# A change to a kernel

A Trainium2 kernel in Tile. Each change is traced through the code before it is run; then its result is given, and at the end why.

## The inputs

From the reference program:

~~~python
D_MODEL = 1024
BATCH = 1
SEQ = 512
DEPTH = 1
CHUNK = 64
Q_BLOCK = 128
SB_HEADS = 8
SB_HEAD_DIM = 64
SB_WIDTH = SB_HEADS * SB_HEAD_DIM
HG_HEADS = 4
HG_HEAD_DIM = 128
HG_WIDTH = HG_HEADS * HG_HEAD_DIM
N_BRANCH = 2
D_FF = 4 * D_MODEL
IN_COLS = 3 * SB_WIDTH + 4 * HG_WIDTH + N_BRANCH * D_MODEL
EPS = 1e-6
DEPTH_2 = 2
GRID_W = 64
CTX_LEN = 256
N_MIXERS = 2
N_A = (DEPTH_2 + 1) // 2
N_B = DEPTH_2 // 2
MLA_HEADS = 8
QK_NOPE = 128
QK_ROPE = 64
V_DIM = 128
QK_DIM = QK_NOPE + QK_ROPE
Q_LORA = 384
KV_LORA = 256
ROPE_THETA = 10000.0
GM_CHUNK = 128
GM_GROUPS = 8
GM_HALF = 2 * D_MODEL
GM_GROUP_DIM = GM_HALF // GM_GROUPS
FFN_HIDDEN = 4 * D_MODEL
N_MOD = 6
_drawn_inputs = setup_inputs
def setup_inputs(seed=0):
    out = dict(first_inputs(seed))
    for name, value in second_inputs(seed + 1).items():
        if name != "x":
            out[name + "_2"] = value
    return out
def setup_inputs(seed=0):
    import zlib
    import numpy as np
    out = dict(_drawn_inputs(seed))
    spreads = {}
    factors = {'b_gate': 6.064,
     'lb_logits': 2.766,
     'hg_norm_g': 3.349,
     'ctx_2': 4.913,
     'norm_mix_g_2': 3.259,
     'mla_q_a_norm_2': 8.0,
     'mla_kv_a_norm_2': 8.0,
     'mla_q_norm_2': 8.0,
     'mla_k_norm_2': 8.0,
     'gm_ln_g_2': 5.454,
     'gm_ln_b_2': 24.207,
     'gm_bs_2': 5.698,
     'norm_ffn_g_2': 4.561}
    for name, (base, spread) in spreads.items():
        noise = np.random.default_rng([zlib.crc32(name.encode()), seed]).standard_normal(out[name].shape)
        drawn = base * np.exp(spread * noise) if base else spread * noise
        out[name] = __import__('jax').numpy.asarray(drawn.astype(out[name].dtype))
    for name, factor in factors.items():
        out[name] = (out[name] * factor).astype(out[name].dtype)
    return out
~~~

## The kernel

This version passes the check below. Parts that the changes do not touch are left out, as marked.

~~~python
from contextlib import ExitStack, contextmanager
import numpy as np
import concourse.bass as bass
import concourse.tile as tile
from concourse import mybir
F32 = mybir.dt.float32
F32R = mybir.dt.float32r
BF16 = mybir.dt.bfloat16
U8 = mybir.dt.uint8
U32 = mybir.dt.uint32
I32 = mybir.dt.int32
AF = mybir.ActivationFunctionType
ALU = mybir.AluOpType
AX = mybir.AxisListType
PSUM = bass.MemoryType.PSUM
T = 512
TC = 256
EPS = 1e-6
ORDER = """
H0f0 S0f1 S0f2 S0f0 S0a S0z0 S0t0 S0z1 S0z2 S0t1 S0t2 S0z3 S0z4 S0t3 S0v0 H0f1 H0f2 S0t4 H0f3 S1f2 H0a H0c S1f1
S0z5 S0z6 H0b H0d H0e H0l7 H0l4 H0l1 S1f0 H0l5 H0l2 S0t5 S0t6 H0l0 H0l6 H0l3 S0z7 H0o H0p H0r S0t7 S0v1 S1a S1z0
S1t0 S1z1 S1t1 S1z2 S1t2 S1z3 S1t3 S1z4 S1z5 S1v0 S1t4 S1t5 H2f2 S1z6 S1z7 S2f0 S1t6 S2f1 S1t7 S2f2 S1v1 S2a
S2z0 S2t0 S3f1 S2z1 H1f1 S2z2 S2z3 S2t1 S2t2 S2t3 H1f0 S2z4 S2z5 S2v0 S2t4 S2t5 S2z6 S3f0 S2z7 H3f3 S2t6 H1f2
S2t7 H1f3 H1a H1c S2v1 H1b H1d H1e H1l7 S3f2 S3a H1l3 H2f3 S3z0 H1l2 S3t0 S3z1 H1l4 H1l6 S3z2 H3f0 H1l0 S3t1
S3t2 S3z3 S3t3 S3z4 S3v0 H1l5 S3z5 S3t4 H1l1 S3t5 S3z6 S3t6 H2f1 H1o H1p B4 S3z7 S3t7 H2f0 H2a H1r H2c H2b H2d
H2e H2l7 H2l4 S3v1 H3f2 A0 B5 H2l6 G0 H2l1 A1 H3f1 G1 H2l5 H3a H2l0 H2l3 H2l2 H3c H3b H3d H3e H3l3 H3l2 H3l7 A2
H3l1 H3l0 G2 H3l4 A3 H3l6 G3 H3l5 H3o A6 H2o A4 H2p G4 H3p H2r A5 G5 G6 B0 H3r M0 B7 A7 G7 B1 B3 M1 B2 M2 M3 M4
B6 M5 M6 M7
"""
TAGS = dict(sb=6, hg=16, gate=7)
LATER = (15, 32, 14, 26, 7, 26, 8, 29, 8, 40, 10, 31, 14, 40, 5, 29)
ADA = ((2, 2, 3, 4, 5, 6, 8, 8, 9, 9, 10, 11, 12, 13, 14, 15, 18, 19, 20, 21, 22, 23, 25, 26, 27, 28, 29, 30, 31, 32, 33, 34, 36, 37, 38, 39, 40, 41, 42, 43, 44, 45, 46, 47, 48, 50, 51, 51), (9, 11, 13, 15, 17, 19, 21, 23, 25, 27, 29, 31, 33, 35, 37, 39, 41, 43, 45, 47, 49, 51, 53, 55))
WARM = 9
FAST = (True, True)
MIXED = ("m0 m1 m2 p0 m3 p1 m4 p2 m5 p3 m6 m7", "m0 m1 p0 m2 p1 m3 m4 p2 m5 p3 m6 m7")
HALF = (slice(0, TC), slice(TC, T))
LEVELS = (64, 32, 16, 8, 4, 2, 1)
COLS = (
    ("g1", 8), ("bg", 16), ("lba", 4), ("lbb", 4), ("hgg", 4), ("g2", 8), ("gf", 8),
    ("ab0", 48), ("ab1", 48), ("nm0", 8), ("nm1", 8), ("nf0", 8), ("nf1", 8),
    ("qan", 3), ("kvan", 2), ("qnn", 1), ("qnp", 1), ("knn", 1), ("knp", 1), ("lng", 16), ("lnb", 16),
)
COL = {}
# ... lines 44 to 47 left out
NCOL = _at
def cut(rs, c):
    return [(h[:, c], l[:, c]) for h, l in rs]
BANKS = dict(k="P", K="PO", q="P", Q="P", v="PO", t="O", a="O", w="P")
BEGIN = "a0 a1 z0 k0 k1 a2 k2 z2 q0 q1 z1 q2 n0 q3 v0 n1 Q2 Q0 K0 v1 K2 v2"
UNITS = ("s0 t0 s1 m0 v0* t1 v1* m1 v2* v3* p0 t2 v4* v5* K1* Q1* p1 o0 o1 o2 p2 o3",
         "t0 s0 k0 s1 t1 m0 m1 k1 t2 p0 p1 o4 k2 o5 p2",
         "s0 s1 t0 t1 n0 q0 m0 t2 q1 m1 p0 p1 p2 q2 q3",
         "t0 s0 s1 m0 m1 Q2 t1 Q0 w0 p0 K0 t2 K2 w1 p1 p2 n1 w2")
MAN = ""
TAIL = "t0 t1 t2 p0 p1 p2 w3"
ENG = dict(scale="P", kr="DP", kp="DP", pt="D", v="D", k="D", cos="P")
CTX = (20, 22, 25, 26, 27, 28, 30)
class Kernel:
    def __init__(self, ctx, tc, aps, tap=None):
        self.ctx, self.tc, self.nc, self.a = ctx, tc, tc.nc, aps
        self.tap = tap or (lambda *x: None)
    def S(self, n=T, dt=F32, name="t"):
        return self.sp.tile([128, n], dt, tag="s", name=name)
    def H(self, name="t"):
        return self.hp.tile([128, TC], F32, tag="h", name=name)
    def F(self, n=T, dt=F32, name="f", tag="f"):
        return self.fp.tile([128, n], dt, tag=tag, name=name, bufs=self.tags.get(tag))
    def P(self, name="ps"):
        return self.pp.tile([128, 512], F32, tag="ps", name=name)
    def O(self, name="po"):
        return self.pp.tile([128, 512], F32, tag="po", name=name)
    def Q(self, name="pq", tag="pq"):
        return self.pq.tile([128, 512], F32, tag=tag, name=name, bufs=self.banks[tag])
    @contextmanager
    def phase(self, name, banks, **tags):
        tc = self.tc
        with tc.tile_pool(name=f"f{name}", bufs=1, reuse_waits="tile") as self.fp, ExitStack() as es:
            self.tags, self.banks = tags, banks
            self.pq = es.enter_context(tc.tile_pool(name=f"q{name}", bufs=1, space=PSUM, reuse_waits="tile"))
            yield
    def col(self, name, i=0):
        c = COL[name] + i
        return self.cols[:, c:c + 1]
    def tt(self, out, a, b, op, eng=None):
        return (eng or self.nc.vector).tensor_tensor(out=out, in0=a, in1=b, op=op)
    def stt(self, out, a, s, b, op0, op1, eng=None):
        (eng or self.nc.vector).scalar_tensor_tensor(out=out, in0=a, scalar=s, in1=b, op0=op0, op1=op1)
    def act(self, out, x, func, scale=1.0, bias=0.0, **k):
        self.nc.scalar.activation(out=out, in_=x, func=func, scale=scale, bias=bias, **k)
    def split_into(self, hi, lo, x, gain=None, eng=None):
        nc = self.nc
        if gain is None:
            nc.scalar.copy(hi, x)
            self.tt(lo, x, hi.bitcast(F32), ALU.subtract, eng)
        else:
            self.act(hi, x, AF.Copy, scale=gain)
            self.stt(lo, x, gain, hi.bitcast(F32), ALU.mult, ALU.subtract)
    def split(self, x, gain=None, n=T, tag=None, eng=None):
        if tag is None:
            hi, lo = self.S(n, F32R, "hi"), self.S(n, F32R, "lo")
        else:
            hi, lo = self.F(n, F32R, "hi", tag), self.F(n, F32R, "lo", tag)
        self.split_into(hi, lo, x, gain, eng)
        return hi, lo
    def wraw(self, src):
        n = src.shape[-1]
        raw = self.wp.tile([128, 1024], F32, tag="wr", name="wr")[:, :n]
        self.last_load = self.nc.sync.dma_start(raw, src)
        return raw
    def wload(self, src):
        n = src.shape[-1]
        raw = self.wraw(src)
        hi = self.wp.tile([128, 1024], F32R, tag="wh", name="wh")[:, :n]
        lo = self.wp.tile([128, 1024], F32R, tag="wl", name="wl")[:, :n]
        self.split_into(hi, lo, raw)
        return hi, lo
    def wkeep(self, src, wide=False):
        raw, out = self.wraw(src), []
        if wide:
            return self.wsplit(self.split(raw, n=1024, tag="big"), 8)
        for i in range(2):
            w = self.split(raw[:, 512 * i:512 * i + 512], tag="f")
            out += self.wsplit(w, 4)
        return out
    def wsplit(self, w, k, c=128):
        hi, lo = w
        return [(hi[:, i * c:(i + 1) * c], lo[:, i * c:(i + 1) * c]) for i in range(k)]
    def mm3(self, out, ls, rs, start=True, stop=True, **k):
        n = len(ls)
        for i, ((lh, ll), (rh, rl)) in enumerate(zip(ls, rs)):
            for j, (l, r) in enumerate(((lh, rh), (lh, rl), (ll, rh))):
                self.nc.tensor.matmul(out, l, r, start=start and i == j == 0, stop=stop and i == n - 1 and j == 2, **k)
                self.tick(out.shape[-1])
    def region(self):
        self.due, self.open = [], self.tc.manual_schedule(engines={mybir.EngineType.PE})
        self.open.__enter__()
    def region_end(self):
        while self.due:
            self.due.pop(0)[1]()
        self.open.__exit__(None, None, None)
        self.due = self.open = None
    def later(self, n, f):
        self.due.append([n, f])
    def tick(self, n):
        if self.due:
            for d in self.due:
                d[0] -= n / 256
            for d in [d for d in self.due if d[0] <= 0]:
                self.due.remove(d)
                d[1]()
    def soon(self):
        return self.tc.high_priority(offset=400)
    def mm(self, out, l, r, start=True, stop=True):
        self.nc.tensor.matmul(out, l, r, start=start, stop=stop)
    def recip(self, out, x):
        self.nc.vector.reciprocal(out=out, in_=x)
    class Sum:
        def __init__(self, k, n=T, gains=None):
            self.k, self.n, self.gains, self.acc = k, n, gains, []
        def add(self, x, m=None):
# ... lines 164 to 176 left out
        def half(self, x, z, m):
            k, g = self.k, self.gains
            sq = k.H("sq")
            k.act(sq, x[:, HALF[z]], AF.Square)
            a = [y[:, HALF[z]] for y in self.acc]
            k.tt(a[0], a[0], sq, ALU.add)
            if g is not None:
                k.stt(a[1], sq, g[:, m, 1:2], a[1], ALU.mult, ALU.add)
        def collect(self, out, z):
            k, n = self.k, len(self.acc)
            for i, x in enumerate(self.acc):
                for t in range(2):
                    c = slice(TC * z + 128 * t, TC * z + 128 * t + 128)
                    r = k.ones[:, 0:2] if n == 1 else k.sel[:, 2 * i:2 * i + 2]
                    k.mm(out[:, 2 * t:2 * t + 2], x[:, c], r, i == t == 0, i == n - 1 and t == 1)
    def small(self, n=8, dt=F32, name="c"):
        return self.cp.tile([128, 16], dt, tag="c", name=name)[:, :n]
    def sums(self, acc, n=T, bank=None):
        ps = (bank or self.P)()
        for t in range(n // 128):
            self.mm(ps[:, 2 * t:2 * t + 2], acc[:, 128 * t:128 * t + 128], self.ones[:, 0:2])
        return ps[:, :n // 64]
    def rsqrt(self, out, x, d):
        v = self.nc.vector
        a = self.small(16, name="ra")[:, :x.shape[1]]
        v.tensor_scalar(out=a, in0=x, scalar1=1.0 / d, scalar2=EPS, op0=ALU.mult, op1=ALU.add)
        self.newton(out, a)
    def newton(self, out, a):
        b = self.small(16, name="rb")[:, :a.shape[1]]
        self.nc.vector.tensor_scalar(out=out.bitcast(I32), in0=a.bitcast(I32), scalar1=-0.5, scalar2=1597463007.0,
                                     op0=ALU.mult, op1=ALU.add)
        for _ in range(3):
            self.tt(b, out, out, ALU.mult)
            self.stt(b, b, -0.5, a, ALU.mult, ALU.mult)
            self.stt(out, b, 1.5, out, ALU.add, ALU.mult)
    def diag(self, c, n=T, i=0):
        k = n // 128
        d = self.S(n, name="diag")
        return d, self.tt(d.rearrange("p (k c) -> p k c", c=128), self.ident[:, None, :].to_broadcast([128, k, 128]),
                          c.rearrange("p (k two) -> p k two", two=2)[:, :, i:i + 1].to_broadcast([128, k, 128]), ALU.mult)
    def spread_diag(self, d, bank=None):
        ps, n = (bank or self.P)(), d.shape[-1]
        self.mm(ps[:, :n], self.ones, d)
        return ps[:, :n]
    def spread(self, c, n=T, bank=None, i=0):
        return self.spread_diag(self.diag(c, n, i)[0], bank)
    def rstd(self, acc, d, n=T, bank=None):
        c = self.small()[:, :n // 64]
        self.rsqrt(c, self.sums(acc, n, bank), d)
        return self.spread(c, n, bank)
    def mod_gain(self, norm, m, which):
        o = self.kp.tile([128, 8], F32, tag=f"mg{self.uid}", name="mg")
        self.uid += 1
        sc = m[:, 8 * which:8 * which + 8]
        c = COL[norm]
        self.stt(o, sc, 1.0, self.cols[:, c:c + 8], ALU.add, ALU.mult)
        return o
    def first(self, ps, ws, xs):
        for c in HALF:
            todo = [(i, x, p, w) for i, x in enumerate(cut(xs, c)) for p, w in zip(ps, ws)]
            for i, x, p, w in sorted(todo, key=lambda t: ps.index(t[2])) if c is HALF[1] else todo:
                self.mm3(p[:, c], w[i:i + 1], [x], i == 0, i == len(xs) - 1)
        self.region_end()
    def down(self, srcs, rs, bank, residual, sums, done, whole=4, begun={}, wide=False):
        for m in range(whole):
            ps = begun[m][0] if m in begun else bank()
# ... lines 243 to 265 left out
                def norm(z=z, cols=cols, when=when):
                    with self.soon():
                        sums.collect(cols, z)
                        then = done(z, cols)
                        def spread():
                            with self.soon():
                                r = self.spread(then[0], TC, self.P, then[2])
                            then[1](r)
                        self.later(when[2 * z + 1], spread)
                self.later(when[2 * z], norm)
    def renorm(self, norm, m, which):
        state = []
        def done(z, cols):
            if not state:
                self.xs = [(self.S(T, F32R, "hl"), self.S(T, F32R, "hl")) for _ in range(8)]
                state.append(self.mod_gain(norm, m, which + 1))
            c = self.small()[:, :4]
            self.rsqrt(c, cols[:, :4], 1024)
            return (c, lambda r: self.modulate(self.xs, self.x, r, state[0], m[:, 8 * which:8 * which + 8], HALF[z]), 0)
        return done
    def modulate(self, out, xs, r, gains, shifts, c):
        for k in range(8):
            t = self.H("mod")
            self.stt(t, xs[k][:, c], gains[:, k:k + 1], r, ALU.mult, ALU.mult)
            hi, lo = (x[:, c] for x in out[k])
            if k % 2:
                self.act(t, t, AF.Identity, bias=shifts[:, k:k + 1])
                self.nc.scalar.copy(hi, t)
                self.tt(lo, t, hi.bitcast(F32), ALU.subtract, self.nc.gpsimd)
            else:
                self.act(hi, t, AF.Identity, bias=shifts[:, k:k + 1])
                self.stt(lo, t, shifts[:, k:k + 1], hi.bitcast(F32), ALU.add, ALU.subtract)
    def context(self):
        nc, a, mc = self.nc, self.a, self.m[2]
        cx, sc = [], self.Sum(self, TC)
# ... lines 301 to 307 left out
        xc = [(self.F(TC, F32R, "hl", "xc"), self.F(TC, F32R, "hl", "xc")) for _ in range(8)]
        self.modulate(xc, cx, r, self.mod_gain("nm0", mc, 1), mc[:, 0:8], slice(0, TC))
        yield
        hi, lo, pe = self.S(T, F32R, "ckv"), self.S(T, F32R, "ckv"), self.S(name="pe")
        raw, ss = [], self.Sum(self, TC)
        for i in range(2):
            ps = self.P()[:, :TC]
            self.mm3(ps, self.wsplit(self.wload(a["wkv_a"][i]), 8), xc)
            ss.add(ps)
            t = self.H("ckv")
            self.act(t, ps, AF.Copy, scale=self.col("kvan", i))
            raw.append(t)
            yield
        ps = self.P()[:, :TC]
        self.mm3(ps, self.wsplit(self.wload(a["wkv_a"][2]), 8), xc)
        self.act(pe[:, TC:], ps, AF.Square)
        self.act(pe[:, :TC], ps, AF.Copy, scale=self.col("knp"))
        yield
        r = self.rstd(ss.acc[0], 256, TC)
        c = []
        for i in range(2):
            self.tt(raw[i], raw[i], r, ALU.mult)
            self.split_into(hi[:, HALF[i]], lo[:, HALF[i]], raw[i])
            c.append((hi[:, HALF[i]], lo[:, HALF[i]]))
        self.ctx_kv = c, pe[:, :TC], pe[:, TC:]
    def ada_begin(self):
        nc, a = self.nc, self.a
        self.sc = []
        for i in range(2):
            t = self.F(1024, F32, "silu", "silu")
            nc.sync.dma_start(t, a["cc"][i:i + 1, :].to_broadcast([128, 1024]))
            for j in range(2):
# ... lines 340 to 344 left out
        self.silu = self.dp.tile([1, 1024], F32, tag="silu", name="silu")
        nc.sync.dma_start(self.silu, self.sc[0][0:1, :])
    def ada_again(self):
        self.sc = [self.F(1024, F32, "silu", "silu")]
        self.nc.sync.dma_start(self.sc[0], self.silu.to_broadcast([128, 1024]))
    def ada(self, layer, lo, hi):
        nc = self.nc
        for n in range(lo, hi):
            w = self.wp.tile([128, 1024], F32, tag="wr", name="ada")
# ... lines 354 to 359 left out
                d = self.F(1024, BF16, "adaj", "adaj")
                nc.vector.scalar_tensor_tensor(out=d, in0=w, scalar=1.0, in1=s, op0=ALU.mult, op1=ALU.mult,
                                               accum_out=m[:, n:n + 1])
        c = COL[f"ab{layer}"]
        for m in ([self.m[0]] if layer == 0 else [self.m[1]]):
            self.tt(m[:, lo:hi], m[:, lo:hi], self.cols[:, c + lo:c + hi], ALU.add)
        if layer == 0 and lo < 16:
            h = min(hi, 16)
            self.tt(self.m[2][:, lo:h], self.m[2][:, lo:h], self.cols[:, c + lo:c + h], ALU.add)
    def block_sums(self, xs, eng=None):
        B = [[] for _ in range(7)]
        a0, a1 = HALF
        add, sub = ALU.add, ALU.subtract
        def step(k):
            x, y = (self.S(name="bx") for _ in range(2))
            for z, (h, l) in ((x, xs[k]), (y, xs[k + 4])):
                self.tt(z, h.bitcast(F32), l.bitcast(F32), add, eng)
            out = [(self.F(TC, F32R, "bh", "cb"), self.F(TC, F32R, "bl", "cb")) for _ in range(3)]
            out.append(tuple(z[:, a1] for z in xs[k]))
            t, u = (self.S(name="bt") for _ in range(2))
            t1, t2, t3, t4 = t[:, a0], t[:, a1], u[:, a0], u[:, a1]
            for i, (d, p, q) in enumerate(((t1, x[:, a1], x[:, a0]), (t2, y[:, a1], t1), (t3, y[:, a1], x[:, a1]))):
                self.tt(d, p, q, sub, eng)
                self.split_into(*out[i], d)
            self.tt(t4, y[:, a0], t2, sub, eng)
            for i, b in enumerate((tuple(z[:, a0] for z in xs[k]), tuple(z[:, a0] for z in xs[k + 4]),
                                   tuple(z[:, a1] for z in xs[k + 4]), out[3], *out[:3])):
                B[i].append(b)
            return lambda: self.split_into(*out[3], t4)
        return B, step
    def seven(self, w, w_next, B, eng):
        nc = self.nc
        r0, r1 = self.wraw(w), self.wraw(w_next)
        lo, hi = slice(0, 512), slice(512, 1024)
        a11, a12, a21, a22 = r0[:, lo], r0[:, hi], r1[:, lo], r1[:, hi]
        add, sub = ALU.add, ALU.subtract
        a0, a1 = HALF
        s3, s1, s2, s4 = (self.S(name="ws") for _ in range(4))
        def pair(*parts):
            h, l = (self.wp.tile([128, 1024], F32R, tag=t, name=t) for t in ("wh", "wl"))
            for i, p in enumerate(parts):
                c = slice(512 * i, 512 * i + 512)
                self.split_into(h[:, c], l[:, c], p)
            return [self.wsplit((h[:, 512 * i:512 * i + 512], l[:, 512 * i:512 * i + 512]), 4) for i in range(len(parts))]
        self.tt(s3, a11, a21, sub, eng)
        self.tt(s1, a21, a22, add, eng)
        self.tt(s2, s1, a11, sub, eng)
        self.tt(s4, a12, s2, sub, eng)
        y, x = self.O(), self.P()
        w11, w3 = pair(a11, s3)
        w1, w2 = pair(s1, s2)
        w12, w22 = pair(a12, a22)
        w4, = pair(s4)
        p, s, v = self.H("p1"), self.S(name="p57"), self.H("u2")
        u = [self.S(name="u") for _ in range(2)]
        k = dict(skip_group_check=True)
        self.mm3(x[:, a0], w11, B[0], True, True)
        nc.scalar.copy(p, x[:, a0])
        self.mm3(y[:, a1], w3, B[6], True, False)
        self.mm3(y[:, a0], w1, B[4], False, True)
        nc.scalar.copy(s, y)
        self.mm3(x[:, a1], w2, B[5], False, True, **k)
        self.tt(v, x[:, a1], p, add)
        self.tt(u[1][:, a1], s[:, a0], s[:, a1], add)
        self.tt(u[1][:, a1], u[1][:, a1], v, add)
        self.mm3(x[:, a0], w12, B[1], False, True, **k)
        nc.scalar.copy(u[0][:, a0], x[:, a0])
        self.mm3(y[:, a1], w22, B[3], False, False, **k)
        self.tt(u[1][:, a0], y[:, a1], v, add)
        self.mm3(y[:, a0], w4, B[2], False, True, **k)
        self.tt(u[0][:, a1], y[:, a0], v, add)
        return u
    def mlp(self, w1, w2, xs, residual, scale=None, extra=None, down=None, begin=None, fast=None):
        step = [0]
        count, start = begin or (3, lambda ps, ws: self.first(ps, ws, xs))
        def tick():
            if extra:
                extra(step[0])
                step[0] += 1
        def ff1(g, between=None):
            r = []
            for j in range(8):
                if g == j == 0:
                    begun = [self.Q() for _ in range(count)]
                    start(begun, [self.wsplit(self.wload(w1[i]), 8) for i in range(count)])
                if g == 0 and j < count:
                    ps = begun[j]
                else:
                    w = self.wload(w1[g * 8 + j])
                    ps = self.O() if j % 2 else self.P()
                    self.mm3(ps, self.wsplit(w, 8), xs)
                t = self.F(name="relu", tag="relu")
                if scale is None:
                    self.nc.vector.tensor_scalar(out=t, in0=ps, scalar1=0.0, scalar2=None, op0=ALU.max)
                else:
                    self.stt(t, ps, 0.0, scale, ALU.max, ALU.mult)
                self.act(t, t, AF.Square)
                r.append(self.split(t, tag="f"))
                if between:
                    between(j)
                tick()
            return r
        def ff2(g, acts, tiles=range(8)):
            if g == 3 and down:
                self.down([[w2[g * 8 + m]] for m in range(8)], acts, self.Q, residual, *down)
                return
            for m in tiles:
                w = self.wload(w2[g * 8 + m])
                ps = self.Q()
                self.mm3(ps, self.wsplit(w, 8), acts)
                x = residual(m, ps, slice(0, T))
                if g == 3:
                    self.nc.sync.dma_start(self.a["out"][m], x)
                tick()
        def ff1_fast(g, j, r):
            u = self.seven(w1[g * 8 + j], w1[g * 8 + j + 4], B, fast)
            for i in (1, 0):
                self.stt(u[i], u[i], 0.0, u[i], ALU.max, ALU.mult)
                r[j + 4 * i] = self.split(u[i], tag="f")
                tick()
        if fast:
            B, sums = self.block_sums(xs)
            late = []
            acts = ff1(0, lambda j: late.append(sums(j - 3)) if 3 <= j < 7 else None)
            for f in late:
                f()
            for g in range(3):
                nx = [None] * 8
                for what in (MIXED[0] if g == 0 else MIXED[1]).split():
                    i = int(what[1])
                    if what[0] == "p":
                        ff1_fast(g + 1, i, nx)
                    else:
                        ff2(g, acts, (i,))
                acts = nx
            ff2(3, acts)
            return
        acts = ff1(0)
        for g in range(4):
            nx = ff1(g + 1) if g < 3 else None
            ff2(g, acts)
            acts = nx
    def run(self):
        nc, tc, ctx, a = self.nc, self.tc, self.ctx, self.a
        self.uid, self.edge, self.due = 0, 0, None
        self.kp = kp = ctx.enter_context(tc.tile_pool(name="const", bufs=1))
        self.wp = ctx.enter_context(tc.tile_pool(name="w", bufs=3))
        self.sp = ctx.enter_context(tc.tile_pool(name="s", bufs=30))
        self.cp = ctx.enter_context(tc.tile_pool(name="c", bufs=12))
        self.dp = ctx.enter_context(tc.tile_pool(name="d", bufs=1, space=bass.MemoryType.DRAM))
        self.pp = ctx.enter_context(tc.tile_pool(name="ps", bufs=2, space=PSUM))
        self.cols = kp.tile([128, NCOL], F32, tag="cols", name="cols")
        self.ones = kp.tile([128, 128], F32, tag="ones", name="ones")
        nc.vector.memset(self.ones, 1.0)
        self.eps = kp.tile([128, 1], F32, tag="eps", name="eps")
        nc.vector.memset(self.eps, EPS)
        self.ident = kp.tile([128, 128], F32, tag="ident", name="ident")
        self.sel = kp.tile([128, 8], F32, tag="sel", name="sel")
        self.m = m0, m1, mc = [kp.tile([128, 48], F32, tag=f"m{i}", name="m") for i in range(3)]
        with self.phase("a", dict(wT=3, o=1), xs=16, qv=8, hm=2, rs=1, lb=1, **TAGS):
            self.mixer_one()
        self.hp = ctx.enter_context(tc.tile_pool(name="h", bufs=6))
        with self.phase("b", dict(pq=4), f=32, relu=2, silu=2, adaj=1, cx=8, xc=16):
            self.mlp_one()
        with self.phase("c", dict(pl=2, pc=1, o=1), cs=2, pe0=1, kd=1, ckv0=4, v=13, qpe=4, qn=5, k=16, pt=4,
                        pr=4, sm=6, rq=2):
            self.mla(m0, mc)
        with self.phase("d", dict(pq=4), f=32, relu=3, cb=24, silu=1, adaj=1):
            self.mla_out(m0)
            self.tap("x2", self.x)
            self.modulated_mlp(0, m0)
        self.tap("x3", self.x)
        with self.phase("e", dict(pq=4), f=40, big=3, st=4, mv=1, b=2, silu=1, adaj=1):
            self.gmlp(m1)
        self.tap("x4", self.x)
        with self.phase("f", dict(pq=4), f=32, relu=4, cb=24):
            self.modulated_mlp(1, m1)
    def mlp_one(self):
        nc, a, h = self.nc, self.a, self.x
        xs, r2 = self.xs, self.S(name="rstd")
        self.tap("h", h)
        def norm():
            c = self.small()
            with self.soon():
                self.rsqrt(c, self.sums(self.ss.acc[0], T, self.O), 1024)
                d = self.diag(c)
                self.norm_end = d[1].ins
            def spread():
                with self.soon():
                    nc.scalar.copy(r2, self.spread_diag(d[0], self.O))
            self.later(44, spread)
        def start(ps, ws):
            self.region()
            self.later(26, norm)
            for k in range(8):
                for p, w in zip(ps, ws):
                    self.mm3(p, w[k:k + 1], xs[k:k + 1], k == 0, k == 7)
            self.region_end()
        self.ada_begin()
        g2 = self.kp.tile([128, 16], F32, tag="g2", name="g2").rearrange("p (k two) -> p k two", two=2)
        nc.vector.memset(g2[:, :, 0:1], 1.0)
        gf = self.cols[:, COL["gf"]:COL["gf"] + 8].unsqueeze(2)
        self.tt(g2[:, :, 1:2], gf, gf, ALU.mult)
        m0 = self.m[0]
        def residual(m, ps, c):
            self.tt(h[m][:, c], h[m][:, c], ps, ALU.add)
            return h[m]
        ctx = self.context()
        def extra(i):
            for n in range(48):
                if ADA[0][n] == i:
                    with self.tc.issue_after(self.norm_end):
                        self.ada(0, n, n + 1)
            if i in CTX:
                next(ctx, None)
        self.c1 = self.kp.tile([128, 8], F32, tag="c1", name="c1")
        gs = self.kp.tile([128, 8], F32, tag="gh", name="gh")
        def done(z, cols):
            if z == 0:
                self.xs = [(self.S(T, F32R, "hl"), self.S(T, F32R, "hl")) for _ in range(8)]
                self.tt(gs, self.mod_gain("nm0", m0, 1), self.cols[:, COL["gf"]:COL["gf"] + 8], ALU.mult)
            a, e, v = self.small(4), self.small(4), self.nc.vector
            v.tensor_scalar(out=a, in0=cols[:, :4], scalar1=1.0 / 1024, scalar2=None, op0=ALU.mult)
            a1, a2 = (a.rearrange("p (t two) -> p t two", two=2)[:, :, i:i + 1] for i in range(2))
            v.tensor_scalar(out=a1, in0=a1, scalar1=EPS, scalar2=None, op0=ALU.add)
            self.stt(a2, a1, EPS, a2, ALU.mult, ALU.add)
            self.newton(e, a)
            v.tensor_copy(out=self.c1[:, 4 * z:4 * z + 4], in_=e)
            return e, lambda r: self.modulate(self.xs, h, r, gs, m0[:, 0:8], HALF[z]), 1
        self.h = h
        self.mlp(a["ff1"], a["ff2"], xs, residual, r2, extra, (self.Sum(self, gains=g2), done), begin=(2, start))
        self.tap("h2", h)
    def mixer_one(self):
        nc, tc, a = self.nc, self.tc, self.a
        xs, ssq, ws = [], self.Sum(self), {}
        parts = {}
        for m in (0, 4, 8):
            parts[m] = [self.wp.tile([128, 1024], d, tag=t, name=t) for t, d in (("wr", F32), ("wh", F32R), ("wl", F32R))]
            ws[m] = parts[m][1:]
        x = [self.S(name="x") for _ in range(8)]
        with tc.manual_schedule(engines={mybir.EngineType.SP}):
            nc.sync.dma_start(self.cols, a["cols"])
            for k in range(8):
                c = slice(128 * k, 128 * k + 256)
                nc.sync.dma_start(x[k], a["xT"][k])
                for m, (raw, _, _) in parts.items() if k % 2 == 0 else ():
                    nc.sync.dma_start(raw[:, c], a["w_in"][m][:, c])
            nc.sync.dma_start(self.ident, a["ident"])
        ps = self.O()
        for _ in range(WARM):
            self.mm(ps[:, :128], self.ones, self.ones)
        for k in range(8):
            c = slice(128 * k, 128 * k + 256)
            for raw, hi, lo in parts.values() if k % 2 == 0 else ():
                self.split_into(hi[:, c], lo[:, c], raw[:, c])
            xs.append(self.split(x[k], self.col("g1", k), tag="xs"))
            ssq.add(x[k])
        nc.sync.dma_start(self.sel, a["sel"])
        pre = {m: self.Q("pre", "wT") for m in ws}
        for k in range(8):
            for m, w in ws.items():
                self.mm3(pre[m], self.wsplit(w, 8)[k:k + 1], xs[k:k + 1], k == 0, k == 7)
        state = {}
        def norm():
            if not state:
                state["r"] = self.S(name="rstd")
                nc.scalar.copy(state["r"], self.rstd(ssq.acc[0], 1024, bank=self.O))
            return state["r"]
        def feat(m, name="u", tag="f"):
            ps = pre.pop(m, None)
            if ps is None:
                w = self.wload(a["w_in"][m])
                ps = self.P()
                self.mm3(ps, self.wsplit(w, 8), xs)
            t = self.F(name=name, tag=tag)
            self.tt(t, ps, norm(), ALU.mult)
            return t
# ... lines 637 to 645 left out
        for p in range(4):
            self.sb_pair(p, do, feat, qz, vz, osb)
            self.hgrn(p, do, feat, ohg)
        gates, part = {}, {}
        def gate(b, m):
            t = gates[b, m] = feat(28 + 8 * b + m, "gate", "gate")
            self.act(t, t, AF.Sigmoid, bias=self.col("bg", 8 * b + m))
# ... lines 653 to 670 left out
        for what in ORDER.split():
            do[what]()
        self.x, self.xs, self.ss = [], [], self.Sum(self)
# ... lines 674 to 719 left out
        def turn(h, i):
            if i == 0:
                bank = [self.Q("wT", "wT") for _ in range(3)]
                s["wT"] = [bank[0], bank[1], bank[2], bank[1][:, 384:]]
            b = s["b", h, i]
            for j in range(i + 1):
                nc.tensor.transpose(s["wT"][j][:, 128 * (i - j):128 * (i - j) + 128], b[:, 128 * j:128 * j + 128],
                                    self.ident)
# ... lines 728 to 743 left out
        def qkv(i):
            s[i] = feat(4 * i + p, "qkv", "sb")
# ... lines 746 to 767 left out
        small = self.F(16, name="small", tag="lb")
        lb, oml, mx, eb = (small[:, 4 * i:4 * i + 4] for i in range(4))
        ca, cb = (self.cols[:, COL[n]:COL[n] + 4] for n in ("lba", "lbb"))
# ... lines 771 to 780 left out
    def hgrn(self, h, do, feat, out):
        nc, lb, oml, masks, reset, s = self.nc, self.lb, self.oml, self.masks, self.reset, {}
        C3 = lambda x: x.rearrange("p (c t) -> p c t", t=128)
        def fiqg(i):
            s[i] = feat(12 + 4 * i + h, "fiqg", "hg")
# ... lines 786 to 817 left out
        def edges():
            q, k, b = s[2], s["k"], s["b"]
            eb = self.F(name="eb", tag="hg")
            self.act(eb, b, AF.Exp)
            qe = self.F(name="qe", tag="hg")
            self.tt(qe, q, eb, ALU.mult)
            d = self.F(name="d", tag="hg")
            b3 = C3(b)
            self.tt(C3(d), b3[:, :, 127:128].to_broadcast([128, 4, 128]), b3, ALU.subtract)
            self.act(d, d, AF.Exp)
            self.tt(d, d, k, ALU.mult)
            s.update(eb=eb, qe=qe, d=d)
        def turn():
            d = s["d"]
            kt = self.O("kt")
            for j in range(3):
                nc.tensor.transpose(kt[:, 128 * j:128 * j + 128], d[:, 128 * j:128 * j + 128], self.ident)
            kd = self.F(name="kd", tag="hg")
            nc.scalar.copy(kd[:, :384], kt[:, :384])
            s["kd"] = kd
# ... lines 838 to 850 left out
        def level(l):
            q, k, b, sT = s[2], s["k"], s["b"], s["sT"]
            ps = self.O("sc")
            if l < 7:
                w = LEVELS[l]
                x = self.F(name="x", tag="hg")
                B = lambda y: y.rearrange("p (c t) -> p c t", t=2 * w)
# ... lines 858 to 884 left out
        def norm():
            c = s["c"] = self.small()
            self.rsqrt(c, self.sums(s["ss"], T, self.O), 128)
        def gated():
            oo = s["oo"]
            self.tt(oo, oo, self.spread(s["c"], T, self.O), ALU.mult)
            self.tt(oo, oo, s[3], ALU.mult)
            self.tap(f"ohg{h}", [oo])
            out[h] = oo
# ... lines 894 to 898 left out
        for l in range(8):
            do[f"{n}l{l}"] = lambda l=l: level(l)
    def residual(self, m, ps, gate, c):
        self.stt(self.x[m][:, c], ps, gate, self.x[m][:, c], ALU.mult, ALU.add)
        return self.x[m]
    def modulated_mlp(self, layer, m):
        nc, a = self.nc, self.a
        xs = self.xs
        if layer == 0:
            self.ada_again()
        def residual(i, ps, c):
            return self.residual(i, ps, m[:, 40 + i:41 + i], c)
        def extra(i):
            for n in range(len(ADA[1])):
                if layer == 0 and ADA[1][n] == i:
                    self.ada(1, n, n + 1)
        self.mlp(a["f1"][layer], a["f2"][layer], xs, residual, None, extra,
                 (self.Sum(self), self.renorm("nm1", self.m[1], 0)) if layer == 0 else None, fast=FAST[layer] and nc.vector)
    def mla(self, m, mc):
        nc, a = self.nc, self.a
        xs = self.xs
        self.saved = self.dp.tile([8, 128, T], F32, tag="saved", name="saved")
# ... lines 921 to 926 left out
        def bank(kind):
            b = BANKS[kind]
            used["b" + kind] = n = used.get("b" + kind, -1) + 1
            return dict(P=self.P, O=self.O)[b[n % len(b)]]()
        def eng(kind):
            e = ENG[kind]
            used[kind] = n = used.get(kind, -1) + 1
            return dict(P=nc.gpsimd, D=nc.vector)[e[n % len(e)]]
        def rope(x):
            s = self.S(name="rot")
            nc.vector.stream_shuffle(s, x, swap)
            self.tt(s, s, sin, ALU.mult, nc.gpsimd)
            self.tt(x, x, cos, ALU.mult, eng("cos"))
            self.tt(x, x, s, ALU.add)
# ... lines 941 to 948 left out
        NS = (T, TC)
# ... lines 950 to 957 left out
        rk, rk2, spe = (self.kp.tile([128, 12], F32, tag=n, name=n) for n in ("rk", "rk2", "spe"))
        rcq = self.kp.tile([128, 8], F32, tag="rcq", name="rcq")
        rb = rcq.rearrange("p (t two) -> p t two", two=2)[:, :, 0:1].to_broadcast([128, 4, 2])
        cq, sqq = [], self.Sum(self)
        def latent(i):
            ps = bank("a")
            self.mm3(ps, self.wsplit(self.wload(a["wq_a"][i]), 8), xs)
            sqq.add(ps)
            cq.append(self.split(ps, self.col("qan", i)))
            if i == 2:
                xs.clear()
        def query_settle():
            self.rsqrt(rcq, self.sums(sqq.acc[0], T), 384)
        kd = self.F(768, name="kd", tag="kd")
        def settle():
            nc.vector.memset(rk, 1.0)
            self.rsqrt(rk[:, :8], self.sums(ss.acc[0], T), 256)
            self.tt(rk2, rk, rk, ALU.mult)
            ps = self.P()
            for t in range(6):
                x = pe2[:, 128 * t:128 * t + 128] if t < 4 else self.ctx_kv[2][:, 128 * (t - 4):128 * (t - 4) + 128]
                self.mm(ps[:, 2 * t:2 * t + 2], x, sel[:, 6:8])
            nc.vector.tensor_copy(out=spe, in_=ps[:, :12])
            rope(pe)
        def turn_rot():
            for z in range(2):
                ps = self.O(name="pT")[:, :NS[z]]
                for t in range(NS[z] // 128):
                    nc.tensor.transpose(ps[:, 128 * t:128 * t + 128], kv[z][1][:, 128 * t:128 * t + 128], self.ident)
                nc.scalar.copy(kd[:, T * z:T * z + NS[z]], ps)
        self.o = []
        H = lambda x: x.rearrange("p (h c) -> p h c", h=2)
        B = lambda x: x.rearrange("p (j c) -> p j c", c=128)
# ... lines 991 to 1027 left out
        def key_turn(w, i):
            w.k[i] = []
            for src, gain in ((w.kr, self.col("knn")), (w.kp, None)):
                ps = bank("K")
                for j in range(4):
                    n = 2 * j + i if i < 2 else 2 * (4 + j % 2) + j // 2
                    nc.tensor.transpose(ps[:, 128 * j:128 * j + 128], B(src[n // 4])[:, n % 4], self.ident)
                w.k[i].append(self.split(ps, gain, tag="k", eng=None if gain is not None else eng("k")))
        def queries(w, t):
            if t == 0:
                w.wq = [self.wload(a["wq"][w.p][:, :768]), self.wload(a["wq"][w.p][:, 768:])]
                w.qr = [self.S(name="qr") for _ in range(3)]
            ps = bank("q")[:, :384]
            tt = slice(128 * t, 128 * t + 128)
            for k in range(3):
                g, s = w.wq[k // 2], slice(384 * (k % 2), 384 * (k % 2) + 384)
                self.mm3(ps, [(cq[k][0][:, tt], cq[k][1][:, tt])], [(g[0][:, s], g[1][:, s])], k == 0, k == 2)
            nc.scalar.copy(w.qr[t // 2][:, 256 * (t % 2):256 * (t % 2) + 256], ps[:, :256])
            nc.scalar.copy(w.qr[2][:, tt], ps[:, 256:])
# ... lines 1047 to 1096 left out
            def __init__(u, w, h, half):
                u.w, u.h, u.half = w, h, half
                u.probs = []
            def scores(u, i):
                w, h = u.w, u.h
                t = 2 * u.half + i
                tt = slice(128 * t, 128 * t + 128)
                if i == 0:
                    u.pc, u.pl = self.Q("pc", "pc"), []
                ps = self.Q("pl", "pl")
                u.pl.append(ps)
                q, qpe = [x[:, tt] for x in w.qn[h]], w.qpe[h][:, tt]
                for out, k, r in ((ps, *w.k[h]), (H(u.pc)[:, i], *[[H(y)[:, h] for y in x] for x in w.k[2]])):
                    for j, (x, y) in enumerate(((q[0], k[0]), (q[0], k[1]), (q[1], k[0]), (qpe, r[0]), (qpe, r[1]))):
                        self.mm(out, x, y, j == 0, j == 4)
# ... lines 1112 to 1125 left out
                eng("scale").tensor_scalar(out=e, in0=e, scalar1=sm[:, 3:4], scalar2=None, op0=ALU.mult)
                u.probs.append(e)
            def turn(u, j):
                if j == 0:
                    u.pt = []
                ps = bank("t")
                for b in range(2):
                    for i in range(2):
                        at = 256 * b + 128 * i
                        nc.tensor.transpose(ps[:, at:at + 128],
                                            u.probs[i][:, 128 * (2 * j + b):128 * (2 * j + b) + 128], self.ident)
                u.pt.append(self.split(ps, tag="pt", eng=eng("pt")))
# ... lines 1138 to 1157 left out
        def early_split(i):
            os.append(self.split(self.o[i]))
        def early(i):
            m, g = divmod(i, 2)
            if g == 0:
                self.begun[m] = bank("w"), self.wsplit(self.wload(a["wo"][m]), 8)
            ps, w = self.begun[m]
            self.mm3(ps, w[3 * g:3 * g + 3], os[3 * g:3 * g + 3], g == 0, False)
# ... lines 1166 to 1183 left out
        begin, units = BEGIN.split(), [x.split() for x in UNITS]
# ... lines 1185 to 1208 left out
    def gmlp(self, m):
        nc, a = self.nc, self.a
        xs = self.xs
        ws = self.F(1024, name="ws", tag="big")
# ... lines 1213 to 1255 left out
        for c in range(16):
# ... lines 1257 to 1276 left out
            um.append(self.split(u, tag="f"))
        def residual(i, ps, c):
            for _ in range(min(2, len(todo))):
                self.ada(1, todo[0], todo.pop(0) + 1)
            return self.residual(i, ps, m[:, 16 + i:17 + i], c)
        self.down([[a["gw_o"][i, g] for g in range(2)] for i in range(8)], um, self.Q, residual, self.Sum(self),
                  self.renorm("nf1", m, 3), 6, wide=True)
def _stat(w):
    k, m = w.shape
    return w.reshape(k // 128, 128, m // 128, 128).transpose(2, 1, 0, 3).reshape(m // 128, 128, k)
def _mov(w):
    k, n = w.shape
    return w.reshape(k // 256, 2, 128, n // 512, 512).transpose(3, 0, 2, 1, 4).reshape(n // 512, k // 256, 128, 1024)
def _down(w):
    return w.reshape(4, 8, 128, 8, 128).transpose(0, 3, 2, 1, 4).reshape(32, 128, 1024)
def _rope():
    half = 32
    inv = (np.float32(10000.0) ** (-np.arange(0, half, 2, dtype=np.float32) / np.float32(half))).astype(np.float32)
    row = np.repeat(np.arange(T // 64, dtype=np.float32), 64)
    col = np.tile(np.arange(64, dtype=np.float32), T // 64)
    ar, ac = row[:, None] * inv, col[:, None] * inv
    ang = np.concatenate([ar, ar, ac, ac], axis=1)
    sign = np.where((np.arange(64) // 16) % 2 == 0, -1.0, 1.0).astype(np.float32)
    return np.tile(np.cos(ang).T, (2, 1)), np.tile((np.sin(ang) * sign).T, (2, 1))
def layout(i):
# ... lines 1302 to 1328 left out
    vec = dict(g1=i["norm1_g"][0], bg=i["b_gate"][0], lba=lb[0], lbb=lb[1], hgg=i["hg_norm_g"][0],
# ... lines 1330 to 1332 left out
               qnn=qn[:128], qnp=np.tile(qn[128:], 2), knn=kn[:128], knp=np.tile(kn[128:], 2),
# ... lines 1334 to 1344 left out
def kernel(**inputs):
# ... lines 1346 to 1349 left out
    aps = {n[3:]: nc.dram_tensor(n, x.shape, mybir.dt.from_np(x.dtype), kind="ExternalInput").ap()
           for n, x in arrays.items()}
    aps["out"] = nc.dram_tensor("out_T", (8, 128, T), F32, kind="ExternalOutput").ap()
# ... lines 1353 to 1358 left out
~~~

## The check

Each version is built for the chip and then run in the instruction-level simulator with its race detector on. The run must end, and the outputs must be finite and agree with the reference within bounds. A version can fail by a data race, a semaphore race, a deadlock, NaN or inf, wrong values, a read of memory that it has not written, or a refusal by the build. The simulator fills memory that was never written with NaN and refuses most reads of bytes that still belong to an earlier tile. Tile gives a tile its slot at its first write; tiles of one tag take their slots in the order in which the code first writes them, while other ready work may be reordered; a deadlock over slots is found when the kernel is built. The race detector takes semaphore waits and drains, with what follows from them, as order. Queue order serves between TensorE's matmuls and transposes, except in the row-tile case below; on another engine it does not order a compute instruction's write after an earlier compute instruction's read, whatever the distance. It also counts as data races, when nothing orders them, two engines on one PSUM bank and 32-partition quadrant, reads included; two matmuls from different row tiles of one tiling mode into one bank and quadrant; and two Pool instructions in which different Q7 cores both read or both write the same 16 partitions, the cores being counted from each operand's start partition. A wait on an engine's compute instruction covers its earlier compute instructions. Most reads of SBUF or PSUM bytes last written under another tensor's name are refused, padding included.

## Change 1, to the kernel above

~~~diff
--- before.py
+++ after.py
@@ -29,7 +29,7 @@
 """
 TAGS = dict(sb=6, hg=16, gate=7)
 LATER = (15, 32, 14, 26, 7, 26, 8, 29, 8, 40, 10, 31, 14, 40, 5, 29)
-ADA = ((2, 2, 3, 4, 5, 6, 8, 8, 9, 9, 10, 11, 12, 13, 14, 15, 18, 19, 20, 21, 22, 23, 25, 26, 27, 28, 29, 30, 31, 32, 33, 34, 36, 37, 38, 39, 40, 41, 42, 43, 44, 45, 46, 47, 48, 50, 51, 51), (9, 11, 13, 15, 17, 19, 21, 23, 25, 27, 29, 31, 33, 35, 37, 39, 41, 43, 45, 47, 49, 51, 53, 55))
+ADA = ((2, 2, 3, 3, 4, 5, 6, 7, 8, 8, 9, 10, 11, 12, 13, 14, 24, 24, 25, 26, 27, 28, 29, 30, 31, 32, 33, 34, 35, 36, 37, 38, 39, 40, 41, 42, 43, 44, 45, 46, 47, 48, 49, 50, 51, 52, 53, 54), (9, 11, 13, 15, 17, 19, 21, 23, 25, 27, 29, 31, 33, 35, 37, 39, 41, 43, 45, 47, 49, 51, 53, 55))
 WARM = 9
 FAST = (True, True)
 MIXED = ("m0 m1 m2 p0 m3 p1 m4 p2 m5 p3 m6 m7", "m0 m1 p0 m2 p1 m3 m4 p2 m5 p3 m6 m7")
@@ -57,7 +57,7 @@
 MAN = ""
 TAIL = "t0 t1 t2 p0 p1 p2 w3"
 ENG = dict(scale="P", kr="DP", kp="DP", pt="D", v="D", k="D", cos="P")
-CTX = (20, 22, 25, 26, 27, 28, 30)
+CTX = (8, 15, 16, 17, 18, 19, 20)
 class Kernel:
     def __init__(self, ctx, tc, aps, tap=None):
         self.ctx, self.tc, self.nc, self.a = ctx, tc, tc.nc, aps
@@ -366,7 +366,7 @@
         if layer == 0 and lo < 16:
             h = min(hi, 16)
             self.tt(self.m[2][:, lo:h], self.m[2][:, lo:h], self.cols[:, c + lo:c + h], ALU.add)
-    def block_sums(self, xs, eng=None):
+    def block_sums(self, xs, eng=None, tags=None):
         B = [[] for _ in range(7)]
         a0, a1 = HALF
         add, sub = ALU.add, ALU.subtract
@@ -374,9 +374,9 @@
             x, y = (self.S(name="bx") for _ in range(2))
             for z, (h, l) in ((x, xs[k]), (y, xs[k + 4])):
                 self.tt(z, h.bitcast(F32), l.bitcast(F32), add, eng)
-            out = [(self.F(TC, F32R, "bh", "cb"), self.F(TC, F32R, "bl", "cb")) for _ in range(3)]
+            out = [tuple(self.F(TC, F32R, "b", next(tags) if tags else "cb") for _ in range(2)) for _ in range(3)]
             out.append(tuple(z[:, a1] for z in xs[k]))
-            t, u = (self.S(name="bt") for _ in range(2))
+            t, u = self.two(tags, "bt")
             t1, t2, t3, t4 = t[:, a0], t[:, a1], u[:, a0], u[:, a1]
             for i, (d, p, q) in enumerate(((t1, x[:, a1], x[:, a0]), (t2, y[:, a1], t1), (t3, y[:, a1], x[:, a1]))):
                 self.tt(d, p, q, sub, eng)
@@ -387,31 +387,41 @@
                 B[i].append(b)
             return lambda: self.split_into(*out[3], t4)
         return B, step
-    def seven(self, w, w_next, B, eng):
+    def two(self, small, name):
+        if not small:
+            return [self.S(name=name) for _ in range(2)]
+        t = self.F(1024, name=name, tag="silu")
+        return t[:, :512], t[:, 512:]
+    def seven(self, w, w_next, B, eng, small=None):
         nc = self.nc
         r0, r1 = self.wraw(w), self.wraw(w_next)
         lo, hi = slice(0, 512), slice(512, 1024)
         a11, a12, a21, a22 = r0[:, lo], r0[:, hi], r1[:, lo], r1[:, hi]
         add, sub = ALU.add, ALU.subtract
         a0, a1 = HALF
-        s3, s1, s2, s4 = (self.S(name="ws") for _ in range(4))
-        def pair(*parts):
-            h, l = (self.wp.tile([128, 1024], F32R, tag=t, name=t) for t in ("wh", "wl"))
-            for i, p in enumerate(parts):
-                c = slice(512 * i, 512 * i + 512)
-                self.split_into(h[:, c], l[:, c], p)
-            return [self.wsplit((h[:, 512 * i:512 * i + 512], l[:, 512 * i:512 * i + 512]), 4) for i in range(len(parts))]
+        s3, s1 = self.two(small, "ws")
+        s2, s4 = (s3, s1) if small else self.two(small, "ws")
+        def pair():
+            return [self.wp.tile([128, 1024], F32R, tag=t, name=t) for t in ("wh", "wl")]
+        def part(hl, i, p):
+            c = slice(512 * i, 512 * i + 512)
+            self.split_into(hl[0][:, c], hl[1][:, c], p)
+            return self.wsplit((hl[0][:, c], hl[1][:, c]), 4)
         self.tt(s3, a11, a21, sub, eng)
         self.tt(s1, a21, a22, add, eng)
+        hl = pair()
+        w11, w3 = part(hl, 0, a11), part(hl, 1, s3)
         self.tt(s2, s1, a11, sub, eng)
+        hl = pair()
+        w1 = part(hl, 0, s1)
         self.tt(s4, a12, s2, sub, eng)
+        w2 = part(hl, 1, s2)
+        hl = pair()
+        w12, w22 = part(hl, 0, a12), part(hl, 1, a22)
+        w4 = part(pair(), 0, s4)
         y, x = self.O(), self.P()
-        w11, w3 = pair(a11, s3)
-        w1, w2 = pair(s1, s2)
-        w12, w22 = pair(a12, a22)
-        w4, = pair(s4)
         p, s, v = self.H("p1"), self.S(name="p57"), self.H("u2")
-        u = [self.S(name="u") for _ in range(2)]
+        u = [self.F(name="u", tag="relu") if small else self.S(name="u") for _ in range(2)]
         k = dict(skip_group_check=True)
         self.mm3(x[:, a0], w11, B[0], True, True)
         nc.scalar.copy(p, x[:, a0])
@@ -429,7 +439,7 @@
         self.mm3(y[:, a0], w4, B[2], False, True, **k)
         self.tt(u[0][:, a1], y[:, a0], v, add)
         return u
-    def mlp(self, w1, w2, xs, residual, scale=None, extra=None, down=None, begin=None, fast=None):
+    def mlp(self, w1, w2, xs, residual, scale=None, extra=None, down=None, begin=None, fast=None, plain=1, tags=None):
         step = [0]
         count, start = begin or (3, lambda ps, ws: self.first(ps, ws, xs))
         def tick():
@@ -472,20 +482,31 @@
                     self.nc.sync.dma_start(self.a["out"][m], x)
                 tick()
         def ff1_fast(g, j, r):
-            u = self.seven(w1[g * 8 + j], w1[g * 8 + j + 4], B, fast)
+            u = self.seven(w1[g * 8 + j], w1[g * 8 + j + 4], B, fast, tags)
             for i in (1, 0):
-                self.stt(u[i], u[i], 0.0, u[i], ALU.max, ALU.mult)
+                self.stt(u[i], u[i], 0.0, u[i] if scale is None else scale, ALU.max, ALU.mult)
+                if scale is not None:
+                    self.act(u[i], u[i], AF.Square)
                 r[j + 4 * i] = self.split(u[i], tag="f")
                 tick()
         if fast:
-            B, sums = self.block_sums(xs)
+            B, sums = self.block_sums(xs, tags=tags)
             late = []
-            acts = ff1(0, lambda j: late.append(sums(j - 3)) if 3 <= j < 7 else None)
+            if plain == 1:
+                acts = ff1(0, lambda j: late.append(sums(j - 3)) if 3 <= j < 7 else None)
+            else:
+                acts = ff1(0)
+                nx = ff1(1)
+                for m in range(8):
+                    ff2(0, acts, (m,))
+                    if m >= 4:
+                        late.append(sums(m - 4))
+                acts = nx
             for f in late:
                 f()
-            for g in range(3):
+            for g in range(plain - 1, 3):
                 nx = [None] * 8
-                for what in (MIXED[0] if g == 0 else MIXED[1]).split():
+                for what in (MIXED[0] if g == plain - 1 else MIXED[1]).split():
                     i = int(what[1])
                     if what[0] == "p":
                         ff1_fast(g + 1, i, nx)
@@ -587,7 +608,8 @@
             v.tensor_copy(out=self.c1[:, 4 * z:4 * z + 4], in_=e)
             return e, lambda r: self.modulate(self.xs, h, r, gs, m0[:, 0:8], HALF[z]), 1
         self.h = h
-        self.mlp(a["ff1"], a["ff2"], xs, residual, r2, extra, (self.Sum(self, gains=g2), done), begin=(2, start))
+        self.mlp(a["ff1"], a["ff2"], xs, residual, r2, extra, (self.Sum(self, gains=g2), done), (2, start),
+                 nc.vector, 2, iter(["cx"] * 8 + ["xc"] * 16))
         self.tap("h2", h)
     def mixer_one(self):
         nc, tc, a = self.nc, self.tc, self.a
~~~

### Trace

1. Hunks in order.
- `ADA[0]`: new steps for the 48 modulation columns of layer 0.
- `CTX`: its seven entries move to steps 8, 15 to 20.
- `block_sums`: gains `tags`. The `out` tiles take tags from an iterator, and `t, u` come from `self.two`.
- `two`: new. It gives two `S` tiles, or the halves of one `F(1024, tag="silu")`.
- `seven`: gains `small`. `s2, s4` may alias `s3, s1`. The splits are interleaved, and `u` may take tag `relu`.
- `mlp`: gains `plain` and `tags`. `ff1_fast` gains the `scale` form, and there is a second start for `plain == 2`.
- `mlp_one`: passes `(2, start), nc.vector, 2, iter(["cx"] * 8 + ["xc"] * 16)`.

2. Arguments. After `down` the signature is `begin, fast, plain, tags`, and the call passes `(2, start)`, `nc.vector`, `2`, the iterator, so they match. An iterator object is true even when exhausted, so `if small` stays true in `seven`. The other caller passes `fast=` only, which leaves `plain=1` and `tags=None`.

3. Ticks with `plain == 2`. `ff1(0)` gives 0 to 7, `ff1(1)` 8 to 15, and the eight `ff2(0, acts, (m,))` 16 to 23. Then g=1 and g=2 each have four `p` at two ticks and eight `m` at one: 24 to 39 and 40 to 55. `ff2(3)` returns through `down` with no tick.
The new `ADA[0]` has 16 entries up to 14, then 24, 24, 25 to 54, which is 2 + 30 = 32. The total is 48 and the maximum is 54, below 55, so every column is written.

4. Does the context read `mc` before it is written? `modulate(xc, ...)` needs `mc[:, 0:16]`, columns 0 to 15, finished by step 14. Part of `context` is left out. The printed yields give five segments, and seven entries suggest more before them, so modulate would fall at step 15 or later, after 14. `extra` also runs `ada` before `next(ctx, None)`. On the printed lines the order holds.

5. Tags `cx` and `xc`. Each `sums` call draws 3 × 2 = 6 tags, and four calls draw 24 = 8 + 16. Call 0 takes six `cx`, call 1 two `cx` and four `xc`, calls 2 and 3 six `xc` each. The phase has `cx=8, xc=16`.
Are the context's tiles finished? The last `mm3` on `xc` is in the last segment but one, at step 19 at the latest, and the last segment is at 20 at the latest. `sums(0)` runs after `ff2(0, acts, (4,))`, whose tick is 16 + 4 = 20. All context accesses come earlier in the code, so the slots can be released. The tiles have TC columns of a 4-byte type; no growth shows.

6. Tag `silu`, two slots. `ada_begin` holds two tiles in `self.sc`. Part of `ada` is left out, but `m[2]` receives only columns below 16, so the second tile should be last read at step 14, while `sc[0]` is read until 54. One slot is therefore free for the new tiles. A slot comes from the free pool at first write, so the live `sc[0]` is not forced out.

7. Deadlock over that single slot? Each `sums` call makes one silu tile, and `t4` in it is last read in the deferred `split_into(*out[3], t4)`, which `for f in late` runs after all four calls. Call 1's first write, `tt(t1, ...)`, must wait for the release of call 0's tile, whose last reader stands later in the code.
That reader needs `t4`, the end of the matmuls of `ff1(0)` and `ff1(1)` on `xs[0]`, and call 0's reads of `xs[0]`. Call 1 reads `xs[1]` and `xs[5]` only, so nothing in the reader needs call 1. It writes no new tile, so the first-write order of the tag does not bind it. Ready work may be reordered, so the ACT copy and the vector subtraction can be placed ahead of the blocked `t1`. No cycle appears. This is the tightest place, and it rests on that reordering.

8. Is the in-place write of `xs[k][:, a1]` correct? With `plain == 2` the deferred calls come after both plain `ff1` passes, and only `seven` reads `xs` afterwards through `B[3]`, which expects `t4`. `ff2(0)` uses `acts`, and the context uses `xc`. The order is right.

9. Tag `s`, 30 slots. Likely live at call 0: 16 `xs`, 8 `h`, `r2`, and the context's `hi, lo, pe`: 28. `bx` adds two, reaching 30. Those two are last read in the same call, at `t4` at the latest, so call 1 can follow. `seven` needs one `p57`, hence 29. Parts of the allocations are left out, so this is no exact total, but the unchanged end in `down` has a similar load: 8 + 16 + 3, the accumulators and a diag.

10. Aliasing in `seven`. `s3 = a11 - a21` is split as `w3` before `s2` overwrites `s3` with `s1 - a11`, where `s1 = a21 + a22`. `w1` then splits `s1` before `s4` overwrites it with `a12 - s2`. `w2` splits `s2` and the last part splits `s4`. Every overwrite follows the last read of the old value in the code, and Tile tracks same-tile write-after-read. In the unaliased case the values are the same.

11. Slots of `wh` and `wl`, three each, with four pairs. The fourth pair waits for the first, used by `w11` on `B[0]` and `w3` on `B[6]`. Those matmuls need only the banks `x` and `y`, not the fourth pair. The raw tiles `r0, r1` need two of three `wr` slots. The next `seven` takes its silu half-tiles once `s4` has been split, which waits only on those two matmuls. The question closes.

12. Tag `relu`, two slots. `u[1]` is written first and `u[0]` second, and both halves of each are written before the `stt`. The next `seven` waits for the two `split` calls, which need four `f` slots. At g=1, group 1 holds 16 of 32 and group 0 was released by its eight `ff2`; at g=2 group 1's `m7` frees 16. That suffices.

13. Values. `ff1` uses `stt(t, ps, 0.0, scale, ALU.max, ALU.mult)` then Square, and the fast path does the same with `u`. `scale` is `r2`, [128, 512], one factor per token, so scaling after the block algorithm is exact. With `scale is None` the old form remains. The new point is that sums mix tokens before normalization, so a small-norm token takes rounding from a larger one. With three-term float32r products that stays near fp32 rounding.

14. PSUM. 4 `pq` + 2 + 2 = 8 banks, unchanged. The Trainium skill states that a start matmul clears the bits of its whole bank, so the `start=False` groups in the other half overwrite first; the matmul order is unaltered. The new tensor operations run on vector or ACT with legal operands.

15. Weighing: no certain fault was found. The riskiest access is the single free `silu` slot across the four deferred `t4` reads, closed by their independence of later calls at `return lambda: self.split_into(*out[3], t4)`. Next come the nearly full `s` tag and the unnormalized block sums. The forecast is a pass, with a slot deadlock as the main remaining risk.

Verdict before the run: it passes the check (chance of passing: 73 in 100).

### Result

The version passed the check. It also gave the right result on a Trainium2 chip.

## Why change 1 passed

A near version read memory that it had not written, or went out of bounds:

~~~text
RuntimeError: Attempt to read data for sbuf tensor m_79 (id: 11) accessed memory that's uninitialized
~~~

From that version to this one:

~~~diff
--- before.py
+++ after.py
@@ -30,5 +30,5 @@
 TAGS = dict(sb=6, hg=16, gate=7)
 LATER = (15, 32, 14, 26, 7, 26, 8, 29, 8, 40, 10, 31, 14, 40, 5, 29)
-ADA = ((2, 2, 3, 3, 4, 5, 6, 7, 8, 8, 9, 10, 11, 12, 13, 14, 25, 26, 27, 28, 29, 30, 31, 32, 33, 34, 35, 36, 37, 38, 39, 40, 41, 42, 43, 44, 45, 46, 47, 48, 49, 50, 51, 52, 53, 54, 55, 56), (9, 11, 13, 15, 17, 19, 21, 23, 25, 27, 29, 31, 33, 35, 37, 39, 41, 43, 45, 47, 49, 51, 53, 55))
+ADA = ((2, 2, 3, 3, 4, 5, 6, 7, 8, 8, 9, 10, 11, 12, 13, 14, 24, 24, 25, 26, 27, 28, 29, 30, 31, 32, 33, 34, 35, 36, 37, 38, 39, 40, 41, 42, 43, 44, 45, 46, 47, 48, 49, 50, 51, 52, 53, 54), (9, 11, 13, 15, 17, 19, 21, 23, 25, 27, 29, 31, 33, 35, 37, 39, 41, 43, 45, 47, 49, 51, 53, 55))
 WARM = 9
 FAST = (True, True)
~~~

`extra(i)` writes modulation column `n` only when `ADA[0][n] == i`, and `i` comes from `tick()`. With `plain == 2` the ticks are 8 + 8 for the two `ff1`, 8 for `ff2(0, ...)`, and 16 each for g = 1 and g = 2. That is 56, numbered 0 to 55. The final `ff2(3, acts)` returns from `down` before `tick()`.

The near version's list also has 48 entries, but ends in 56. Entry 47 is then met by no tick, so `ada(0, 47, 48)` is not called and column 47 of the layer-0 tile stays unwritten. The printed reader is `self.residual(i, ps, m[:, 40 + i:41 + i], c)`, which at i = 7 reads column 47. The message names `m_79`, and the tiles of `self.m` carry the name `m`; likely it is `m0`. From its 17th entry the passing list runs `24, 24, 25` and on to 54, where the near version's runs from 25 to 56, so all 48 columns are written.

The rule comes from the code's equality test and the check's ban on unwritten reads. The other tight place, one free `silu` slot under deferred `t4` reads, built without deadlock.

The trace in hindsight. Step 3 decided the case: it counts ticks 0 to 55, 48 entries and a largest entry of 54, and a recount agrees. It did not name the reader of the last column, which is `m[:, 40 + i:41 + i]`.

The result settles the open doubts of step 7 (the build accepts the `silu` reuse), step 9 (the `s` slots suffice) and step 13 (rounding stays within the check), and the chip run also gave the right result. Steps 4 and 5 guessed left-out yields of `context`, step 6 relied on left-out lines of `ada`, and step 9 on left-out allocations.

To carry over. When work is dispatched by an equality test on a tick number and the loop is restructured, count the ticks and check that every scheduled entry lies below that count, then find who reads what the last entry writes.
